# A change to a kernel

A Trainium2 kernel in Tile for eight cores. Each change is traced through the code before it is run; then its result is given, and at the end why.

## The inputs

From the reference program:

~~~python
D_MODEL = 1024
BATCH = 1
SEQ = 512
DEPTH = 1
MEM_LEN = 256
POOL_WIDTH = D_MODEL // 2
POOL_WINDOWS = (2, 4, 8, 16)
POOL_GROUPS = len(POOL_WINDOWS)
POOL_GROUP_WIDTH = POOL_WIDTH // POOL_GROUPS
DIFF_HEADS = 4
DIFF_HEAD_DIM = 64
DIFF_V_DIM = 2 * DIFF_HEAD_DIM
Q_WIDTH = DIFF_HEADS * 2 * DIFF_HEAD_DIM
ATTN_WIDTH = DIFF_HEADS * DIFF_V_DIM
MIX_WIDTH = POOL_WIDTH + ATTN_WIDTH
IN_PROJ_WIDTH = POOL_WIDTH + 2 * Q_WIDTH + ATTN_WIDTH + MIX_WIDTH
Q_BLOCK = 128
ROPE_THETA = 10000.0
CROSS_HEADS = 4
CROSS_HEAD_DIM = D_MODEL // CROSS_HEADS
D_FF = 4 * D_MODEL
NORM_EPS = 1e-6
NEG_BIG = -1e30
kernel_name = "hybrid_pool_diffattn_gated_block"
_drawn_inputs = setup_float32
def setup_float32(seed: int = 0) -> dict:
    key = jax.random.key(0)
    ks = jax.random.split(key, 24)
    f32 = jnp.float32
    def nrm(k, shape, scale):
        return jax.random.normal(k, shape, f32) * scale
    def gain(k, shape):
        return 1.0 + 0.02 * jax.random.normal(k, shape, f32)
    L = DEPTH
    return {
        "x": jax.random.normal(ks[0], (BATCH, SEQ, D_MODEL), f32),
        "mem": jax.random.normal(ks[1], (BATCH, MEM_LEN, D_MODEL), f32),
        "g_mix": gain(ks[2], (L, D_MODEL)),
        "w_in": nrm(ks[3], (L, D_MODEL, IN_PROJ_WIDTH), D_MODEL ** -0.5),
        "w_pool": nrm(ks[4], (L, POOL_GROUPS, POOL_GROUP_WIDTH, POOL_GROUP_WIDTH), POOL_GROUP_WIDTH ** -0.5),
        "pool_scale": gain(ks[5], (L, POOL_WIDTH)),
        "lambda_q1": nrm(ks[6], (L, DIFF_HEAD_DIM), 0.1),
        "lambda_k1": nrm(ks[7], (L, DIFF_HEAD_DIM), 0.1),
        "lambda_q2": nrm(ks[8], (L, DIFF_HEAD_DIM), 0.1),
        "lambda_k2": nrm(ks[9], (L, DIFF_HEAD_DIM), 0.1),
        "g_subln": gain(ks[10], (L, DIFF_V_DIM)),
        "w_out": nrm(ks[11], (L, MIX_WIDTH, D_MODEL), MIX_WIDTH ** -0.5),
        "g_cross": gain(ks[12], (L, D_MODEL)),
        "g_mem": gain(ks[13], (L, D_MODEL)),
        "w_cq": nrm(ks[14], (L, D_MODEL, D_MODEL), D_MODEL ** -0.5),
        "w_ckv": nrm(ks[15], (L, D_MODEL, 2 * D_MODEL), D_MODEL ** -0.5),
        "w_co": nrm(ks[16], (L, D_MODEL, D_MODEL), D_MODEL ** -0.5),
        "g_mlp": gain(ks[17], (L, D_MODEL)),
        "w_up": nrm(ks[18], (L, D_MODEL, D_FF), D_MODEL ** -0.5),
        "w_down": nrm(ks[19], (L, D_FF, D_MODEL), D_FF ** -0.5),
        "g_final": gain(ks[20], (D_MODEL,)),
    }
def setup_float32(seed=0):
    import zlib
    import numpy as np
    out = dict(_drawn_inputs(seed))
    spreads = {}
    factors = {'g_mix': 4.334,
     'pool_scale': 8.0,
     'lambda_q1': 6.903,
     'lambda_k2': 8.0,
     'g_subln': 24.222,
     'g_cross': 8.0,
     'g_mem': 8.0,
     'g_mlp': 12.853,
     'g_final': 8.795}
    for name, (base, spread) in spreads.items():
        noise = np.random.default_rng([zlib.crc32(name.encode()), seed]).standard_normal(out[name].shape)
        drawn = base * np.exp(spread * noise) if base else spread * noise
        out[name] = jnp.asarray(drawn.astype(out[name].dtype))
    for name, factor in factors.items():
        out[name] = (out[name] * factor).astype(out[name].dtype)
    return out
def setup_inputs():
    return {k: jnp.asarray(v).astype(jnp.bfloat16) for k, v in setup_float32(0).items()}
~~~

## The kernel

This version passes the check below.

~~~python
import numpy as np
import ml_dtypes
import concourse.bass as bass
from concourse import mybir
from concourse.libnrt import PhysicalAddress, get_dma_mask_from_physical, logical_to_physical_core_id
from concourse.kernels.custom_comms.operand import DstId, remote_transfer
BF = mybir.dt.bfloat16
F32 = mybir.dt.float32
F32R = mybir.dt.float32r
ACTF = mybir.ActivationFunctionType
ALU = mybir.AluOpType
AX = mybir.AxisListType
POOL_WINDOWS = (2, 4, 8, 16)
ARMS = 256
NEG = -1e30
def input_shard_spec():
    return {
        "mem": (None, "core_a", None),
        "w_out": (None, None, None),
        "w_up": (None, None, ("core_b", "hbm")),
        "w_down": (None, ("core_b", "hbm"), None),
    }
def _order(r):
    return [r, 3 - r, 1 - r, 2 + r]
def _tables():
    pk1 = np.zeros((128, 256), np.float32)
    pk1[:, :128] = np.eye(128)
    for m in range(128):
        base, off = m // 64 * 64, m % 64
        pk1[base + (off + 32) % 64, 128 + m] = 1.0
    rope = np.zeros((8, 128, 1024), np.float32)
    mask = np.zeros((8, 128, 384), np.float32)
    band = np.zeros((8, 128, 640), np.float32)
    inv = (10000.0 ** (-np.arange(0, 64, 2, dtype=np.float32) / 64)).astype(np.float32)
    i = np.arange(128)
    for pid in range(8):
        r, h = pid // 4, pid % 4
        order = _order(r)
        pos = np.concatenate([np.arange(b * 128, b * 128 + 128) for b in order]).astype(np.float32)
        ang = (pos[:, None] * inv[None, :]).astype(np.float32)
        cos, sin = np.cos(ang).T, np.sin(ang).T
        for q in range(4):
            rope[pid, 32 * q:32 * q + 32, :512] = cos
            rope[pid, 32 * q:32 * q + 32, 512:] = sin if q % 2 == 0 else -sin
        mask[pid, :, 0:128] = np.where(i[None, :] <= i[:, None], 0.0, NEG)
        mask[pid, :, 128:256] = NEG if r == 0 else 0.0
        mask[pid, :, 256:384] = NEG if r == 1 else 0.0
        w = POOL_WINDOWS[h]
        def blk(tb, sb):
            t = tb * 128 + i[:, None]
            s = sb * 128 + i[None, :]
            cnt = np.minimum(s + 1, w)
            m = np.where((t <= s) & (t > s - w), 1.0 / cnt, 0.0)
            return m - (t == s)
        b0, b1, b2, b3 = order
        z = np.zeros((128, 128))
        band[pid, :, 0:128] = blk(b0, b0)
        band[pid, :, 128:256] = blk(b2, b0) if b2 == b0 - 1 else z
        band[pid, :, 256:384] = blk(b1, b1)
        band[pid, :, 384:512] = blk(b0, b1) if b0 == b1 - 1 else z
        band[pid, :, 512:640] = blk(b3, b1) if b3 == b1 - 1 else z
    pair = np.zeros((128, 128), np.float32)
    for m in range(128):
        pair[m % 64, m] = 1.0
        pair[m % 64 + 64, m] = 1.0
    c = lambda a: a.astype(ml_dtypes.bfloat16)
    return c(pk1), rope, c(mask), band, pair
def _mask_engines(src, dst, taken, n):
    free = get_dma_mask_from_physical(src, dst) & ~taken
    es = [e for e in range(16) if free >> e & 1][:n]
    assert len(es) == n
    return sum(1 << e for e in es)
def _peers(arm):
    rank = arm.logical % 8
    base = arm.logical - rank
    phys = [logical_to_physical_core_id(base + k, arm.node_id_4 & 1, trn_type="TRN2") for k in range(8)]
    assert phys[rank] == arm.pa.phys
    return rank, phys
def _xfer(phys_src, phys_dst, engines, sem, src, dst):
    pa = PhysicalAddress.from_phys(phys_dst)
    return remote_transfer(
        dst_ids=[DstId(rid=pa.rid, pnc=pa.pnc)],
        dma_engine_mask=engines,
        remote_sem=sem.sem,
        src=src,
        dst=dst,
    )
def kernel(tc, ins, outs):
    nc = tc.nc
    out = outs[0]
    pk1_np, rope_np, mask_np, band_np, pair_np = _tables()
    pk1_d = nc.inline_tensor(pk1_np, name="pk1")
    rope_d = nc.inline_tensor(rope_np, name="ropet")
    mask_d = nc.inline_tensor(mask_np, name="maskt")
    band_d = nc.inline_tensor(band_np, name="bandt")
    pair_d = nc.inline_tensor(pair_np, name="pairt")
    x_d, mem_d = ins["x"], ins["mem"]
    win_d = ins["w_in"][0]
    pid = nc.sync.partition_id()
    gpid = nc.gpsimd.partition_id()
    h = pid % 4
    r = pid // 4
    EPS = 1e-6
    groups = [list(range(8))]
    pool_eng = [mybir.EngineType.Pool]
    import contextlib
    with contextlib.ExitStack() as st:
        sb = st.enter_context(tc.tile_pool(name="sb", bufs=1))
        wk_pool = st.enter_context(tc.tile_pool(name="wk", bufs=2))
        ps = st.enter_context(tc.tile_pool(name="ps", bufs=1, space=bass.MemoryType.PSUM))
        def big(name):
            return ps.tile([128, 512], F32, name=name, tag="big", bufs=5)
        def tpt(name, shape, dt=BF):
            return ps.tile(shape, dt, name=name, tag="tp", bufs=2)
        pk1 = sb.tile([128, 256], BF, name="pk1")
        nc.sync.dma_start(out=pk1[:], in_=pk1_d[:, :])
        ident, perm = pk1[:, 0:128], pk1[:, 128:256]
        gr = sb.tile([64, 128], BF, name="gr")
        nc.vector.memset(gr[:], 0.0)
        for k, nm in enumerate(("g_mix", "g_mem", "g_cross", "g_mlp")):
            nc.scalar.dma_start(out=gr[8 * k:8 * k + 8, :], in_=ins[nm].rearrange("o (c p) -> (o c) p", p=128))
        nc.sync.dma_start(out=gr[32:33, :], in_=ins["pool_scale"][:, bass.ds(h * 128, 128)])
        nc.scalar.dma_start(out=gr[33:34, :], in_=ins["g_subln"][:, :])
        order = [r, 3 - r, 1 - r, 2 + r]
        xt = sb.tile([128, 4, 1024], BF, name="xt", tag="xt")
        for p in range(4):
            nc.sync.dma_start(out=xt[:, p, :], in_=x_d[0, bass.ds(order[p] * 128, 128), :])
        wbf = sb.tile([128, 4, 8, 128], BF, name="wbf", tag="wbf")
        def win_slice(t, col):
            nc.sync.dma_start(out=t, in_=win_d[:, bass.ds(h * 128 + col, 128)].rearrange("(c p) f -> p c f", p=128))
        win_slice(wbf[:, 0], 1024)
        win_slice(wbf[:, 1], 512)
        rope = sb.tile([128, 1024], F32, name="rope", tag="rope")
        nc.sync.dma_start(out=rope[:], in_=rope_d[bass.ds(pid, 1), :, :].rearrange("o p f -> (o p) f"))
        maskt = sb.tile([128, 384], BF, name="maskt")
        nc.sync.dma_start(out=maskt[:], in_=mask_d[bass.ds(pid, 1), :, :].rearrange("o p f -> (o p) f"))
        win_slice(wbf[:, 2], 2560)
        win_slice(wbf[:, 3], 2048)
        wu = sb.tile([128, 8, 128], BF, name="wuu")
        win_slice(wu[:], 0)
        wv = sb.tile([128, 8, 128], BF, name="wvv")
        win_slice(wv[:], 1536)
        band = sb.tile([128, 640], F32R, name="band")
        nc.gpsimd.dma_start(out=band[:], in_=band_d[bass.ds(gpid, 1), :, :].rearrange("o p f -> (o p) f"))
        wpool = sb.tile([128, 128], BF, name="wpool")
        nc.sync.dma_start(out=wpool[:], in_=ins["w_pool"][0, bass.ds(h, 1), :, :].rearrange("o p f -> (o p) f"))
        wo = sb.tile([128, 2, 1024], BF, name="wo")
        for k in range(2):
            nc.sync.dma_start(out=wo[:, k, :], in_=ins["w_out"][0, bass.ds(h * 128 + 512 * k, 128), :])
        memt = sb.tile([128, 1024], BF, name="memt")
        nc.sync.dma_start(out=memt[:], in_=mem_d[0])
        wckv = sb.tile([128, 8, 512], BF, name="wckv", tag="wbf")
        for k in range(2):
            nc.sync.dma_start(out=wckv[:, :, 256 * k:256 * k + 256],
                              in_=ins["w_ckv"][0, :, bass.ds(h * 256 + 1024 * k, 256)].rearrange("(c p) f -> p c f", p=128))
        hl, hb, hr = pid % 2, (pid // 2) % 2, pid // 6
        xo = sb.tile([64, 1024], BF, name="xo")
        nc.sync.dma_start(out=xo[:], in_=x_d[0, bass.ds(nc.s_assert_within(hl * 64 + (r + hb * 3 - hr * 2) * 128, 0, 448, skip_runtime_bounds_check_because="the block index of eight core ids is 0, 3, 1 or 2"), 64), :])
        lamv = sb.tile([128, 4, 64], BF, name="lamv")
        for k, nm in enumerate(("lambda_q1", "lambda_k1", "lambda_q2", "lambda_k2")):
            nc.gpsimd.dma_start(out=lamv[:, k, :], in_=ins[nm][:, :].to_broadcast([128, 64]))
        pairm = sb.tile([128, 128], F32, name="pairm")
        wcq = sb.tile([128, 8, 1024], BF, name="wcq")
        wco = sb.tile([128, 8, 1024], BF, name="wco")
        wup = sb.tile([128, 8, 1024], BF, name="wup")
        for t, src in ((wcq, ins["w_cq"][0]), (wco, ins["w_co"][0]), (wup, ins["w_up"][0])):
            v = src.rearrange("(c p) f -> p c f", p=128)
            for k in range(0, 8, 4):
                nc.sync.dma_start(out=t[:, k:k + 4, :], in_=v[:, k:k + 4, :])
        nc.sync.dma_start(out=pairm[:], in_=pair_d[:, :])
        gfin = sb.tile([128, 512], BF, name="gfin")
        gf_d = ins["g_final"]
        for k in range(2):
            nc.sync.dma_start(out=gfin[64 * k:64 * k + 64, :],
                              in_=gf_d[512 * k:512 * k + 512].unsqueeze(0).to_broadcast([64, 512]))
        kvall = sb.tile([128, 8, 512], BF, name="kvall")
        r1 = sb.tile([128, 4, 512], BF, name="r1")
        h2 = sb.tile([128, 4, 8, 64], BF, name="h2")
        r3 = sb.tile([128, 4, 512], BF, name="r3")
        fin = sb.tile([128, 8, 512], BF, name="fin")
        cc = st.enter_context(tc.collective(
            replica_groups=groups, shared_outs=[kvall[:], r1[:], h2[:], r3[:], fin[:]], sems=7))
        s_kv, s_r1, s_h2, s_a, s_b, s_c, s_fin = cc.sems
        nc.scalar.preload_act_table_set("natural_log_exp_and_others")
        pkr = sb.tile([128, 256], F32R, name="pkr")
        nc.gpsimd.tensor_copy(pkr[:], pk1[:])
        ident_r, perm_r = pkr[:, 0:128], pkr[:, 128:256]
        def cast(eng, dst, w):
            (nc.scalar.copy if eng == "a" else nc.vector.tensor_copy if eng == "v" else nc.gpsimd.tensor_copy)(dst, w)
            return dst
        ones_f = sb.tile([128, 128], F32, name="ones_f")
        nc.vector.memset(ones_f[:], 1.0)
        ones_b = sb.tile([128, 1], BF, name="ones_b")
        nc.vector.memset(ones_b[:], 1.0)
        ident_f = sb.tile([128, 128], F32, name="ident_f")
        nc.gpsimd.tensor_copy(ident_f[:], ident)
        gps = tpt("gps", [128, 64])
        nc.tensor.transpose(gps[:], gr[:], ident[0:64, 0:64])
        gT = sb.tile([128, 64], F32, name="gT")
        nc.vector.tensor_copy(gT[:], gps[:])
        scl2 = sb.tile([128, 2], F32, name="scl2")
        nc.vector.tensor_scalar(scl2[:, 0:1], gT[:, 32:33], 1.0, None, op0=ALU.mult)
        nc.vector.tensor_scalar(scl2[:, 1:2], gT[:, 33:34], 0.8, None, op0=ALU.mult)
        def gcol(k, n):
            return gT[:, 8 * k:8 * k + 8].unsqueeze(2).to_broadcast([128, 8, n])
        eps_t = sb.tile([128, 1], F32, name="eps_t")
        nc.vector.memset(eps_t[:], EPS)
        def rsqrt(dst, v, scale):
            ln = wk_pool.tile([128, 4], F32, name="ln")
            n = dst.shape[1]
            nc.scalar.activation(ln[:, 0:n], v, ACTF.Ln, bias=eps_t[:], scale=scale)
            nc.scalar.activation(dst, ln[:, 0:n], ACTF.Exp, scale=-0.5)
        ss = sb.tile([128, 4], F32, name="ss")
        rs32 = sb.tile([128, 4], F32, name="rs32")
        rsn = sb.tile([128, 4], F32, name="rsn")
        rs4 = sb.tile([128, 4], F32, name="rs4")
        xT = sb.tile([128, 8, 512], F32R, name="xT", tag="xT")
        for p in range(4):
            junk = sb.tile([128, 1024], BF, name="junk", tag="junk")
            nc.scalar.activation(junk[:], xt[:, p, :], ACTF.Square, accum_out=ss[:, p:p + 1])
            tp = tpt(f"xtp{p}", [128, 8, 128])
            for c in range(8):
                nc.tensor.transpose(tp[:, c, :], xt[:, p, c * 128:c * 128 + 128], ident)
            nc.vector.tensor_tensor(xT[:, :, p * 128:p * 128 + 128], tp[:], gcol(0, 128), op=ALU.mult)
        rsqrt(rs32[:], ss[:], 1.0 / 1024)
        nc.vector.tensor_scalar(rs4[:], rs32[:], 0.125, None, op0=ALU.mult)
        nc.vector.tensor_scalar(rsn[:], rs32[:], -1.0, None, op0=ALU.mult)
        wkq = sb.tile([128, 2, 8, 128], F32R, name="wkq", tag="wkq")
        wk = cast("a", wkq[:, 0], wbf[:, 0])
        wq = cast("v", wkq[:, 1], wbf[:, 1])
        kps = big("kps")
        for c in range(8):
            nc.tensor.matmul(kps[:], wk[:, c, :], xT[:, c, :], start=(c == 0), stop=(c == 7))
        qps = big("qps")
        for c in range(8):
            nc.tensor.matmul(qps[:, 0:256], wq[:, c, :], xT[:, c, 0:256], start=(c == 0), stop=(c == 7))
        rb_ps = big("rb_ps")
        for p in range(4):
            dg = wk_pool.tile([128, 128], F32, name="dg")
            nc.vector.tensor_scalar(dg[:], ident_f[:], rs32[:, p:p + 1], None, op0=ALU.mult)
            nc.tensor.matmul(rb_ps[:, p * 128:p * 128 + 128], ones_f[:], dg[:], start=(p == 0), stop=(p == 3), skip_group_check=True)
        rbc = sb.tile([128, 512], F32, name="rbc")
        nc.scalar.copy(rbc[:], rb_ps[:])
        kCS = sb.tile([128, 2, 512], F32R, name="kCS", tag="kCS")
        kC, kS = kCS[:, 0], kCS[:, 1]
        nc.vector.tensor_tensor(kC, kps[:], rope[:, 0:512], op=ALU.mult)
        nc.vector.tensor_tensor(kS, kps[:], rope[:, 512:1024], op=ALU.mult)
        kr = big("kr")
        nc.tensor.matmul(kr[:], ident_r, kC, start=True, stop=False)
        nc.tensor.matmul(kr[:], perm_r, kS, start=False, stop=True)
        kT = sb.tile([128, 512], F32R, name="kT")
        nc.vector.tensor_tensor(kT[:], kr[:], rbc[:], op=ALU.mult)
        qC = sb.tile([128, 256], F32R, name="qC")
        qS = sb.tile([128, 256], F32R, name="qS")
        nc.vector.tensor_tensor(qC[:], qps[:, 0:256], rope[:, 0:256], op=ALU.mult)
        nc.vector.tensor_tensor(qS[:], qps[:, 0:256], rope[:, 512:768], op=ALU.mult)
        qr = big("qr")
        nc.tensor.matmul(qr[:, 0:256], ident_r, qC[:], start=True, stop=False)
        nc.tensor.matmul(qr[:, 0:256], perm_r, qS[:], start=False, stop=True)
        qT = sb.tile([128, 256], F32R, name="qT")
        nc.scalar.copy(qT[:], qr[:, 0:256])
        mx = sb.tile([128, 4], F32, name="mx")
        nb = sb.tile([128, 4], F32, name="nb")
        sm = sb.tile([128, 4], F32, name="sm")
        pA = [sb.tile([128, 256], BF, name=f"pA{c}") for c in range(2)]
        pB = [sb.tile([128, 512], BF, name=f"pB{c}") for c in range(2)]
        scB = [big(f"scB{c}") for c in range(2)]
        scA = [big(f"scA{c}") for c in range(2)]
        for c in range(2):
            lo = 64 * c
            nc.tensor.matmul(scB[c][:], qT[lo:lo + 64, 128:256], kT[lo:lo + 64, :], start=True, stop=False)
        for c in range(2):
            vB = scB[c][:].rearrange("p (a b k) -> p a b k", a=2, b=2)[:, :, 1, :]
            nc.tensor.matmul(vB, ident, bass_view_mask(maskt, 0, 2), start=False, stop=True)
        for c in range(2):
            lo = 64 * c
            kA = kT[lo:lo + 64, :].rearrange("p (a b k) -> p a b k", a=2, b=2)[:, :, 0, :]
            nc.tensor.matmul(scA[c][:, 0:256], qT[lo:lo + 64, 0:128], kA, start=True, stop=False)
        for c in range(2):
            nc.tensor.matmul(scA[c][:, 0:256], ident, maskt[:, 0:256], start=False, stop=True)
        for c in range(2):
            for s, src, dst, n in ((1, scB[c], pB[c], 512), (0, scA[c], pA[c], 256)):
                k = 2 * s + c
                nc.vector.tensor_reduce(mx[:, k:k + 1], src[:, 0:n], axis=AX.X, op=ALU.max)
                nc.vector.tensor_scalar(nb[:, k:k + 1], mx[:, k:k + 1], rs4[:, s:s + 1], -1.0, op0=ALU.mult, op1=ALU.mult)
                nc.scalar.activation(dst[:], src[:, 0:n], ACTF.Exp, bias=nb[:, k:k + 1], scale=rs4[:, s:s + 1],
                                     accum_out=sm[:, k:k + 1])
        lj = sb.tile([128, 2, 64], F32, name="lj")
        nc.vector.tensor_tensor(lj[:], lamv[:].rearrange("p (a b) d -> p a b d", b=2)[:, :, 0, :],
                                lamv[:].rearrange("p (a b) d -> p a b d", b=2)[:, :, 1, :], op=ALU.mult)
        ls = sb.tile([128, 2], F32, name="ls")
        nc.vector.tensor_reduce(ls[:], lj[:], axis=AX.X, op=ALU.add)
        le = sb.tile([128, 2], F32, name="le")
        nc.scalar.activation(le[:], ls[:], ACTF.Exp)
        lam = sb.tile([128, 1], F32, name="lam")
        nc.vector.tensor_tensor(lam[:], le[:, 0:1], le[:, 1:2], op=ALU.subtract)
        nlam = sb.tile([128, 1], F32, name="nlam")
        nc.vector.tensor_scalar(nlam[:], lam[:], 0.2, -1.0, op0=ALU.add, op1=ALU.mult)
        rec = sb.tile([128, 4], F32, name="rec")
        nc.vector.reciprocal(rec[:], sm[:])
        recl = sb.tile([128, 4], F32, name="recl")
        nc.vector.tensor_scalar(recl[:], rec[:], nlam[:], None, op0=ALU.mult)
        aA = sb.tile([128, 256], BF, name="aA")
        aB = sb.tile([128, 512], BF, name="aB")
        for s, pp, a in ((1, pB, aB), (0, pA, aA)):
            n = 512 if s else 256
            t = wk_pool.tile([128, 512], BF, name="at")
            nc.vector.tensor_scalar(t[:, 0:n], pp[1][:], recl[:, 2 * s + 1:2 * s + 2], None, op0=ALU.mult)
            nc.vector.scalar_tensor_tensor(a[:], pp[0][:], rec[:, 2 * s:2 * s + 1], t[:, 0:n], op0=ALU.mult, op1=ALU.add)
        gb = big("gb")
        for s in range(2):
            w = sb.tile([128, 8, 128], F32R, name=f"wg{s}", tag=f"wg{s}")
            cast("av"[s], w[:], wbf[:, 2 + s])
            for c in range(8):
                nc.tensor.matmul(gb[:, 256 * s:256 * s + 256], w[:, c, :], xT[:, c, 0:256], start=(c == 0 and s == 0),
                                 stop=(c == 7), skip_group_check=True)
        gt = sb.tile([128, 512], F32, name="gt")
        for s in range(2):
            nc.vector.scalar_tensor_tensor(gt[:, 256 * s:256 * s + 256], gb[:, 256 * s:256 * s + 256], -1.0, rbc[:, 0:256],
                                           op0=ALU.mult, op1=ALU.mult)
        nc.scalar.activation(gt[:], gt[:], ACTF.Exp)
        nc.vector.tensor_scalar(gt[:], gt[:], 1e30, 1.0, op0=ALU.min, op1=ALU.add)
        nc.scalar.activation(gt[:], gt[:], ACTF.Ln)
        nc.scalar.activation(gt[:], gt[:], ACTF.Exp, scale=-1.0)
        gaT, gpT = gt[:, 0:256], gt[:, 256:512]
        wuv = sb.tile([128, 8, 256], F32R, name="wuv")
        nc.gpsimd.tensor_copy(wuv[:, :, 0:128], wu[:])
        nc.scalar.copy(wuv[:, :, 128:256], wv[:])
        u = sb.tile([128, 4, 128], F32R, name="u")
        vv = sb.tile([128, 4, 128], BF, name="vv")
        for p2 in range(2):
            b = big(f"uvb{p2}")
            for q in range(2):
                p = 2 * p2 + q
                for c in range(8):
                    nc.tensor.matmul(b[:, 256 * q:256 * q + 256], xT[:, c, p * 128:p * 128 + 128], wuv[:, c, :],
                                     start=(c == 0 and q == 0), stop=(c == 7), skip_group_check=True)
            for q in range(2):
                p = 2 * p2 + q
                nc.scalar.mul(u[:, p, :], b[:, 256 * q:256 * q + 128], rs32[:, p:p + 1])
                nc.vector.tensor_scalar(vv[:, p, :], b[:, 256 * q + 128:256 * q + 256], rs32[:, p:p + 1], None, op0=ALU.mult)
        mixT = sb.tile([128, 2, 256], F32R, name="mixT")
        zb = big("zb")
        for k, (p, s) in enumerate(((0, 0), (2, 0), (1, 1), (0, 1), (3, 1))):
            nc.tensor.matmul(zb[:, 128 * s:128 * s + 128], u[:, p, :], band[:, 128 * k:128 * k + 128],
                             start=(k == 0), stop=(k in (1, 4)), skip_group_check=True)
        zT = sb.tile([128, 256], F32R, name="zT")
        nc.scalar.copy(zT[:], zb[:, 0:256])
        wpool_r = sb.tile([128, 128], F32R, name="wpool_r")
        cast("p", wpool_r[:], wpool[:])
        nc.tensor.matmul(zb[:, 256:512], wpool_r[:], zT[:], start=True, stop=True, skip_group_check=True)
        nc.vector.scalar_tensor_tensor(mixT[:, 0, :], zb[:, 256:512], scl2[:, 0:1], gpT, op0=ALU.mult, op1=ALU.mult)
        atp = tpt("atp", [128, 6, 128])
        for k in range(4):
            nc.tensor.transpose(atp[:, 2 + k, :], aB[:, 128 * k:128 * k + 128], ident)
        for k in range(2):
            nc.tensor.transpose(atp[:, k, :], aA[:, 128 * k:128 * k + 128], ident)
        aT = sb.tile([128, 6, 128], BF, name="aT")
        nc.scalar.copy(aT[:, 2:6, :], atp[:, 2:6, :])
        nc.vector.tensor_copy(aT[:, 0:2, :], atp[:, 0:2, :])
        ob = big("ob")
        for k in range(4):
            nc.tensor.matmul(ob[:, 128:256], aT[:, 2 + k, :], vv[:, k, :], start=(k == 0), stop=(k == 3), skip_group_check=True)
        for k, p in enumerate((0, 2)):
            nc.tensor.matmul(ob[:, 0:128], aT[:, k, :], vv[:, p, :], start=False, stop=(k == 1), skip_group_check=True)
        oss = sb.tile([128, 2], F32, name="oss")
        ors = sb.tile([128, 2], F32, name="ors")
        om = sb.tile([128, 256], F32R, name="om")
        for s in range(2):
            oj = sb.tile([128, 128], BF, name="oj", tag="junk")
            nc.scalar.activation(oj[:], ob[:, 128 * s:128 * s + 128], ACTF.Square, accum_out=oss[:, s:s + 1])
        rsqrt(ors[:], oss[:], 1.0 / 128)
        for s in range(2):
            nc.vector.tensor_scalar(om[:, 128 * s:128 * s + 128], ob[:, 128 * s:128 * s + 128], ors[:, s:s + 1], None, op0=ALU.mult)
        otp = tpt("otp", [128, 256], F32)
        for s in range(2):
            nc.tensor.matmul(otp[:, 128 * s:128 * s + 128], om[:, 128 * s:128 * s + 128], ident_r, start=(s == 0), stop=True, skip_group_check=True)
        nc.vector.scalar_tensor_tensor(mixT[:, 1, :], otp[:], scl2[:, 1:2], gaT, op0=ALU.mult, op1=ALU.mult)
        res = ps.tile([128, 8, 64], F32, name="res")
        for c in range(8):
            nc.tensor.matmul(res[:, c, :], xo[:, c * 128:c * 128 + 128], ident[0:64, 0:64],
                             start=(c == 0), stop=False, skip_group_check=True)
        wor = sb.tile([128, 2, 1024], F32R, name="wor", tag="xt")
        cast("p", wor[:], wo[:])
        wo = wor
        snd1 = sb.tile([128, 4, 8, 64], BF, name="snd1", tag="wg0")
        wb = [big(f"wb{k}") for k in range(4)]
        for k in range(2):
            for dc in range(8):
                nc.tensor.matmul(wb[dc // 2][:, (dc % 2) * 256:(dc % 2) * 256 + 256], wo[:, k, dc * 128:dc * 128 + 128],
                                 mixT[:, k, :], start=(k == 0 and dc % 2 == 0), stop=(k == 1), skip_group_check=True)
        for b in range(4):
            eng = nc.vector.tensor_copy if b % 2 == 0 else nc.scalar.copy
            eng(snd1[:, :, 2 * b:2 * b + 2, :].rearrange("p j c n -> p c j n"),
                wb[b][:].rearrange("p (c j n) -> p c j n", c=2, j=4))
        for arm in tc.SwitchCoreId(pool_eng, n=ARMS):
            rank, phys = _peers(arm)
            g, me = rank // 4 * 4, rank % 4
            tr, taken = [], 0
            for d in range(4):
                m = _mask_engines(phys[rank], phys[g + d], taken, 4)
                taken |= m
                tr.append(_xfer(phys[rank], phys[g + d], m, s_r1,
                                snd1[:, d, :, :].rearrange("p c n -> p (c n)"), r1[:, me, :]))
            cc.remote_dma_fused(tr)
        mss = sb.tile([128, 1], F32, name="mss")
        mj = sb.tile([128, 1024], BF, name="junk", tag="junk")
        nc.scalar.activation(mj[:], memt[:], ACTF.Square, accum_out=mss[:])
        mrs = sb.tile([128, 1], F32, name="mrs")
        rsqrt(mrs[:], mss[:], 1.0 / 1024)
        mtp = tpt("mtp", [128, 8, 128])
        for c in range(8):
            nc.tensor.transpose(mtp[:, c, :], memt[:, c * 128:c * 128 + 128], ident)
        memT = sb.tile([128, 8, 128], F32R, name="memT", tag="wg1")
        nc.vector.tensor_tensor(memT[:], mtp[:], gcol(1, 128), op=ALU.mult)
        memTb = sb.tile([128, 8, 128], BF, name="memTb")
        nc.vector.tensor_copy(memTb[:], memT[:])
        wck = sb.tile([128, 8, 256], F32R, name="wck", tag="wkq")
        nc.scalar.copy(wck[:, 0:4, :], wckv[:, 0:4, 0:256])
        nc.vector.tensor_copy(wck[:, 4:8, :], wckv[:, 4:8, 0:256])
        mb_ps = tpt("mb_ps", [128, 128], F32)
        mdg = sb.tile([128, 128], F32, name="mdg")
        nc.vector.tensor_scalar(mdg[:], ident_f[:], mrs[:], None, op0=ALU.mult)
        nc.tensor.matmul(mb_ps[:], ones_f[:], mdg[:], start=True, stop=True)
        mbc = sb.tile([128, 128], F32, name="mbc")
        nc.scalar.copy(mbc[:], mb_ps[:])
        kvb = big("kvb")
        for d in range(2):
            for c in range(8):
                nc.tensor.matmul(kvb[:, 128 * d:128 * d + 128], wck[:, c, 128 * d:128 * d + 128], memT[:, c, :],
                                 start=(c == 0 and d == 0), stop=(c == 7), skip_group_check=True)
        for c in range(8):
            nc.tensor.matmul(kvb[:, 256:512], memTb[:, c, :], wckv[:, c, 256:512], start=False, stop=(c == 7), skip_group_check=True)
        kvo = sb.tile([128, 512], BF, name="kvo")
        for d in range(2):
            nc.vector.tensor_tensor(kvo[:, 128 * d:128 * d + 128], kvb[:, 128 * d:128 * d + 128], mbc[:], op=ALU.mult)
        nc.scalar.mul(kvo[:, 256:512], kvb[:, 256:512], mrs[:])
        cc.remote_dma_broadcast_einops(kvall[:], kvo[:], remote_sem=s_kv, repeat="R p f -> S p R f")
        cc.wait_inc(s_kv, 16, acquire=[kvall[:]])
        cc.wait_inc(s_r1, 16, acquire=[r1[:]])
        resf = res[:].rearrange("p c n -> p (c n)")
        for j in range(4):
            nc.tensor.matmul(resf, ident, r1[:, j, :], start=False, stop=(j == 3), skip_group_check=True)
        def row_stat(tag):
            sq = sb.tile([128, 8, 64], BF, name="sq", tag="junk")
            nc.scalar.activation(sq[:], res[:], ACTF.Square)
            sp = tpt("sp" + tag, [128, 1], F32)
            for c in range(8):
                for q in range(2):
                    nc.tensor.matmul(sp[64 * q:64 * q + 64, :], sq[:, c, :], ones_b[:], start=(c == 0), stop=(c == 7),
                                     skip_group_check=True)
            return sp
        wdn = sb.tile([128, 8, 1024], BF, name="wdn", tag="xT")
        wdv = ins["w_down"][0].rearrange("(c p) f -> p c f", p=128)
        for k in range(0, 8, 4):
            nc.sync.dma_start(out=wdn[:, k:k + 4, :], in_=wdv[:, k:k + 4, :])
        x1g = sb.tile([128, 8, 64], BF, name="x1g")
        nc.vector.tensor_tensor(x1g[:], res[:], gcol(2, 64), op=ALU.mult)
        qcp = big("qcp")
        for dc in range(8):
            for k in range(8):
                nc.tensor.matmul(qcp[:, dc * 64:dc * 64 + 64], wcq[:, k, dc * 128:dc * 128 + 128], x1g[:, k, :],
                                 start=(dc == 0 and k == 0), stop=(k == 7), skip_group_check=True)
        qcT = sb.tile([128, 8, 64], BF, name="qcT")
        nc.vector.tensor_copy(qcT[:, 0:4, :].rearrange("p c n -> p (c n)"), qcp[:, 0:256])
        nc.scalar.copy(qcT[:, 4:8, :].rearrange("p c n -> p (c n)"), qcp[:, 256:512])
        sp1 = row_stat("1")
        cr2 = sb.tile([128, 1], F32, name="cr2")
        crr = sb.tile([128, 1], F32, name="crr")
        rsqrt(crr[:], sp1[:], 1.0 / 1024)
        nc.vector.tensor_scalar(cr2[:], crr[:], 1.0 / 16, None, op0=ALU.mult)
        csp = big("csp")
        for pr in range(2):
            for c in range(2):
                for hf in range(2):
                    hd = 2 * pr + hf
                    kv_k = kvall[:].rearrange("p (a q) f -> p a q f", a=2)[:, :, hd, 128 * c:128 * c + 128]
                    nc.tensor.matmul(csp[64 * hf:64 * hf + 64, 256 * pr:256 * pr + 256], qcT[:, 2 * hd + c, :], kv_k,
                                     start=(pr == 0 and c == 0), stop=(c == 1), skip_group_check=True)
        cmx = sb.tile([128, 2], F32, name="cmx")
        nc.vector.tensor_reduce(cmx[:], csp[:].rearrange("p (a m) -> p a m", a=2), axis=AX.X, op=ALU.max)
        cnb = sb.tile([128, 2], F32, name="cnb")
        nc.vector.tensor_scalar(cnb[:], cmx[:], cr2[:], -1.0, op0=ALU.mult, op1=ALU.mult)
        csm = sb.tile([128, 2], F32, name="csm")
        cp = sb.tile([128, 2, 256], BF, name="cp")
        crec = sb.tile([128, 2], F32, name="crec")
        cpn = sb.tile([128, 2, 256], BF, name="cpn")
        ctp = tpt("ctp", [128, 4, 128])
        cpT = sb.tile([128, 4, 128], BF, name="cpT")
        for pr in range(2):
            nc.scalar.activation(cp[:, pr, :], csp[:, 256 * pr:256 * pr + 256], ACTF.Exp, bias=cnb[:, pr:pr + 1],
                                 scale=cr2[:], accum_out=csm[:, pr:pr + 1])
            nc.vector.reciprocal(crec[:, pr:pr + 1], csm[:, pr:pr + 1])
            nc.vector.tensor_scalar(cpn[:, pr, :], cp[:, pr, :], crec[:, pr:pr + 1], None, op0=ALU.mult)
            for mh in range(2):
                nc.tensor.transpose(ctp[:, 2 * pr + mh, :], cpn[:, pr, 128 * mh:128 * mh + 128], ident)
            eng = nc.vector.tensor_copy if pr == 0 else nc.scalar.copy
            eng(cpT[:, 2 * pr:2 * pr + 2, :], ctp[:, 2 * pr:2 * pr + 2, :])
        ocp = big("ocp")
        for hd in range(4):
            pr, hf = hd // 2, hd % 2
            for d in range(2):
                ch = 2 * hd + d
                for mh in range(2):
                    nc.tensor.matmul(ocp[:, 64 * ch:64 * ch + 64], kvall[:, hd + 4 * mh, 256 + 128 * d:384 + 128 * d],
                                     cpT[:, 2 * pr + mh, 64 * hf:64 * hf + 64],
                                     start=(hd == 0 and d == 0 and mh == 0), stop=(mh == 1), skip_group_check=True)
        ocT = sb.tile([128, 8, 64], BF, name="ocT")
        nc.vector.tensor_copy(ocT[:, 0:4, :].rearrange("p c n -> p (c n)"), ocp[:, 0:256])
        nc.scalar.copy(ocT[:, 4:8, :].rearrange("p c n -> p (c n)"), ocp[:, 256:512])
        for dc in range(8):
            for k in range(8):
                nc.tensor.matmul(res[:, dc, :], wco[:, k, dc * 128:dc * 128 + 128], ocT[:, k, :],
                                 start=False, stop=(k == 7), skip_group_check=True)
        nc.vector.tensor_tensor(h2[:, 0, :, :], res[:], gcol(3, 64), op=ALU.mult)
        for arm in tc.SwitchCoreId(pool_eng, n=ARMS):
            rank, phys = _peers(arm)
            g, me = rank // 4 * 4, rank % 4
            tr, taken = [], 0
            for k in range(1, 4):
                d = (me + k) % 4
                m = _mask_engines(phys[rank], phys[g + d], taken, 5)
                taken |= m
                tr.append(_xfer(phys[rank], phys[g + d], m, s_h2,
                                h2[:, 0, :, :].rearrange("p c n -> p (c n)"),
                                h2[:, 4 - k, :, :].rearrange("p c n -> p (c n)")))
            cc.remote_dma_fused(tr)
        cc.wait_inc(s_h2, 15, acquire=[h2[:]])
        sp2 = row_stat("2")
        v2 = sb.tile([128, 1], F32, name="v2")
        r2 = sb.tile([128, 1], F32, name="r2")
        nc.vector.tensor_scalar(v2[:], sp2[:], 1.0 / 1024, EPS, op0=ALU.mult, op1=ALU.add)
        nc.vector.reciprocal(r2[:], v2[:])
        dg2 = sb.tile([128, 128], BF, name="dg2")
        nc.vector.tensor_scalar(dg2[:], ident, r2[:], None, op0=ALU.mult)
        x2b = sb.tile([128, 8, 64], BF, name="x2b")
        nc.scalar.copy(x2b[:], res[:])
        actT = sb.tile([128, 8, 256], BF, name="actT", tag="rope")
        for f2 in range(4):
            ub = big(f"ub{f2}")
            for q in range(2):
                fc = 2 * f2 + q
                for k in range(8):
                    nc.tensor.matmul(ub[:, 256 * q:256 * q + 256], wup[:, k, fc * 128:fc * 128 + 128], h2[:, :, k, :],
                                     start=(q == 0 and k == 0), stop=(k == 7), skip_group_check=True)
            rl = wk_pool.tile([128, 512], BF, name="rl")
            nc.scalar.activation(rl[:], ub[:], ACTF.Relu)
            nc.vector.tensor_tensor(actT[:, 2 * f2:2 * f2 + 2, :].rearrange("p a n -> p (a n)"), rl[:], rl[:], op=ALU.mult)
        snd3 = sb.tile([128, 3, 512], BF, name="snd3", tag="kCS")
        for s in (1, 2, 3, 0):
            db = big(f"db{s}")
            for fc in range(8):
                for c in range(2):
                    nc.tensor.matmul(db[64 * c:64 * c + 64, :], actT[:, fc, 64 * s:64 * s + 64], wdn[:, fc, 512 * c:512 * c + 512],
                                     start=(fc == 0), stop=(fc == 7), skip_group_check=True)
            if s == 0:
                nc.vector.tensor_copy(r3[:, 0, :], db[:])
                continue
            (nc.vector.tensor_copy if s % 2 else nc.scalar.copy)(snd3[:, s - 1, :], db[:])
            sem = (None, s_a, s_b, s_c)[s]
            for arm in tc.SwitchCoreId(pool_eng, n=ARMS):
                rank, phys = _peers(arm)
                g, me = rank // 4 * 4, rank % 4
                d = (me + s) % 4
                cc.remote_dma_fused([_xfer(phys[rank], phys[g + d], _mask_engines(phys[rank], phys[g + d], 0, 16), sem,
                                           snd3[:, s - 1, :], r3[:, 4 - s, :])])
        for sem, s in ((s_a, 3), (s_b, 2), (s_c, 1)):
            cc.wait_inc(sem, 16, acquire=[r3[:]])
        fb = big("fb")
        for c in range(8):
            hf, q = c // 4, c % 4
            nc.tensor.matmul(fb[64 * hf:64 * hf + 64, 128 * q:128 * q + 128], x2b[:, c, :], ident,
                             start=(q == 0), stop=False, skip_group_check=True)
        for s in (3, 2, 1, 0):
            nc.tensor.matmul(fb[:], dg2[:], r3[:, s, :], start=False, stop=(s == 0), skip_group_check=True)
        fj = sb.tile([128, 512], BF, name="fj", tag="junk")
        fss = sb.tile([128, 1], F32, name="fss")
        nc.scalar.activation(fj[:], fb[:], ACTF.Square, accum_out=fss[:])
        fsp = tpt("fsp", [128, 1], F32)
        nc.tensor.matmul(fsp[:], pairm[:], fss[:], start=True, stop=True)
        frs = sb.tile([128, 1], F32, name="frs")
        rsqrt(frs[:], fsp[:], 1.0 / 1024)
        fo = sb.tile([128, 512], BF, name="fo")
        nc.vector.scalar_tensor_tensor(fo[:], fb[:], frs[:], gfin[:], op0=ALU.mult, op1=ALU.mult)
        cc.remote_dma_broadcast_einops(fin[:], fo[:], remote_sem=s_fin, repeat="R p f -> S p R f")
        cc.wait_inc(s_fin, 16, acquire=[fin[:]])
        for src in range(8):
            rr, j = src // 4, src % 4
            row = _order(rr)[j // 2] * 128 + 64 * (j % 2)
            for c in range(2):
                eng = nc.sync if c == 0 else nc.scalar
                eng.dma_start(out=out[0, row:row + 64, 512 * c:512 * c + 512], in_=fin[64 * c:64 * c + 64, src, :])
def bass_view_mask(maskt, a, b):
    return maskt[:].rearrange("p (a k) -> p a k", a=3)[:, a:b + 1:b - a, :]
~~~

## The check

Each version is built for the chip and then run in the instruction-level simulator with its race detector on. The run must end, and the outputs must be finite and agree with the reference within bounds. A version can fail by a data race, a semaphore race, a deadlock, NaN or inf, wrong values, a read of memory that it has not written, or a refusal by the build. The simulator fills memory that was never written with NaN and refuses most reads of bytes that still belong to an earlier tile. Tile gives a tile its slot at its first write; tiles of one tag take their slots in the order in which the code first writes them, while other ready work may be reordered; a deadlock over slots is found when the kernel is built. The race detector takes semaphore waits and drains, with what follows from them, as order. Queue order serves between TensorE's matmuls and transposes, except in the row-tile case below; on another engine it does not order a compute instruction's write after an earlier compute instruction's read, whatever the distance. It also counts as data races, when nothing orders them, two engines on one PSUM bank and 32-partition quadrant, reads included; two matmuls from different row tiles of one tiling mode into one bank and quadrant; and two Pool instructions in which different Q7 cores both read or both write the same 16 partitions, the cores being counted from each operand's start partition. A wait on an engine's compute instruction covers its earlier compute instructions. Most reads of SBUF or PSUM bytes last written under another tensor's name are refused, padding included.

## Change 1, to the kernel above

~~~diff
--- before.py
+++ after.py
@@ -112,15 +112,17 @@
             return ps.tile([128, 512], F32, name=name, tag="big", bufs=5)
         def tpt(name, shape, dt=BF):
             return ps.tile(shape, dt, name=name, tag="tp", bufs=2)
-        pk1 = sb.tile([128, 256], BF, name="pk1")
-        nc.sync.dma_start(out=pk1[:], in_=pk1_d[:, :])
-        ident, perm = pk1[:, 0:128], pk1[:, 128:256]
         gr = sb.tile([64, 128], BF, name="gr")
         nc.vector.memset(gr[:], 0.0)
-        for k, nm in enumerate(("g_mix", "g_mem", "g_cross", "g_mlp")):
-            nc.scalar.dma_start(out=gr[8 * k:8 * k + 8, :], in_=ins[nm].rearrange("o (c p) -> (o c) p", p=128))
-        nc.sync.dma_start(out=gr[32:33, :], in_=ins["pool_scale"][:, bass.ds(h * 128, 128)])
-        nc.scalar.dma_start(out=gr[33:34, :], in_=ins["g_subln"][:, :])
+        pk1 = sb.tile([128, 256], BF, name="pk1")
+        nc.scalar.dma_start(out=gr[0:8, :], in_=ins["g_mix"].rearrange("o (c p) -> (o c) p", p=128))
+        nc.scalar.dma_start(out=pk1[:], in_=pk1_d[:, :])
+        ident, perm = pk1[:, 0:128], pk1[:, 128:256]
+        for k, nm in enumerate(("g_mem", "g_cross", "g_mlp")):
+            nc.scalar.dma_start(out=gr[8 * k + 8:8 * k + 16, :], in_=ins[nm].rearrange("o (c p) -> (o c) p", p=128))
+        sr = sb.tile([2, 128], BF, name="sr")
+        nc.gpsimd.dma_start(out=sr[0:1, :], in_=ins["pool_scale"][:, bass.ds((gpid % 4) * 128, 128)])
+        nc.gpsimd.dma_start(out=sr[1:2, :], in_=ins["g_subln"][:, :])
         order = [r, 3 - r, 1 - r, 2 + r]
         xt = sb.tile([128, 4, 1024], BF, name="xt", tag="xt")
         for p in range(4):
@@ -176,7 +178,7 @@
         kvall = sb.tile([128, 8, 512], BF, name="kvall")
         r1 = sb.tile([128, 4, 512], BF, name="r1")
         h2 = sb.tile([128, 4, 8, 64], BF, name="h2")
-        r3 = sb.tile([128, 4, 512], BF, name="r3")
+        r3 = sb.tile([128, 3, 512], BF, name="r3")
         fin = sb.tile([128, 8, 512], BF, name="fin")
         cc = st.enter_context(tc.collective(
             replica_groups=groups, shared_outs=[kvall[:], r1[:], h2[:], r3[:], fin[:]], sems=7))
@@ -199,8 +201,10 @@
         gT = sb.tile([128, 64], F32, name="gT")
         nc.vector.tensor_copy(gT[:], gps[:])
         scl2 = sb.tile([128, 2], F32, name="scl2")
-        nc.vector.tensor_scalar(scl2[:, 0:1], gT[:, 32:33], 1.0, None, op0=ALU.mult)
-        nc.vector.tensor_scalar(scl2[:, 1:2], gT[:, 33:34], 0.8, None, op0=ALU.mult)
+        sps = tpt("sps", [128, 2])
+        nc.tensor.transpose(sps[:], sr[:], ident[0:2, 0:2])
+        nc.vector.tensor_scalar(scl2[:, 0:1], sps[:, 0:1], 1.0, None, op0=ALU.mult)
+        nc.vector.tensor_scalar(scl2[:, 1:2], sps[:, 1:2], 0.8, None, op0=ALU.mult)
         def gcol(k, n):
             return gT[:, 8 * k:8 * k + 8].unsqueeze(2).to_broadcast([128, 8, n])
         eps_t = sb.tile([128, 1], F32, name="eps_t")
@@ -226,8 +230,8 @@
         nc.vector.tensor_scalar(rs4[:], rs32[:], 0.125, None, op0=ALU.mult)
         nc.vector.tensor_scalar(rsn[:], rs32[:], -1.0, None, op0=ALU.mult)
         wkq = sb.tile([128, 2, 8, 128], F32R, name="wkq", tag="wkq")
-        wk = cast("a", wkq[:, 0], wbf[:, 0])
-        wq = cast("v", wkq[:, 1], wbf[:, 1])
+        wk = cast("p", wkq[:, 0], wbf[:, 0])
+        wq = cast("p", wkq[:, 1], wbf[:, 1])
         kps = big("kps")
         for c in range(8):
             nc.tensor.matmul(kps[:], wk[:, c, :], xT[:, c, :], start=(c == 0), stop=(c == 7))
@@ -310,7 +314,7 @@
         gb = big("gb")
         for s in range(2):
             w = sb.tile([128, 8, 128], F32R, name=f"wg{s}", tag=f"wg{s}")
-            cast("av"[s], w[:], wbf[:, 2 + s])
+            cast("p", w[:], wbf[:, 2 + s])
             for c in range(8):
                 nc.tensor.matmul(gb[:, 256 * s:256 * s + 256], w[:, c, :], xT[:, c, 0:256], start=(c == 0 and s == 0),
                                  stop=(c == 7), skip_group_check=True)
@@ -325,7 +329,7 @@
         gaT, gpT = gt[:, 0:256], gt[:, 256:512]
         wuv = sb.tile([128, 8, 256], F32R, name="wuv")
         nc.gpsimd.tensor_copy(wuv[:, :, 0:128], wu[:])
-        nc.scalar.copy(wuv[:, :, 128:256], wv[:])
+        nc.gpsimd.tensor_copy(wuv[:, :, 128:256], wv[:])
         u = sb.tile([128, 4, 128], F32R, name="u")
         vv = sb.tile([128, 4, 128], BF, name="vv")
         for p2 in range(2):
@@ -531,10 +535,17 @@
         r2 = sb.tile([128, 1], F32, name="r2")
         nc.vector.tensor_scalar(v2[:], sp2[:], 1.0 / 1024, EPS, op0=ALU.mult, op1=ALU.add)
         nc.vector.reciprocal(r2[:], v2[:])
-        dg2 = sb.tile([128, 128], BF, name="dg2")
-        nc.vector.tensor_scalar(dg2[:], ident, r2[:], None, op0=ALU.mult)
+        r2s = sb.tile([128, 1], F32, name="r2s")
+        nc.vector.tensor_scalar(r2s[:], r2[:], r2[:], 1.0 / 1024, op0=ALU.mult, op1=ALU.mult)
         x2b = sb.tile([128, 8, 64], BF, name="x2b")
         nc.scalar.copy(x2b[:], res[:])
+        xrp = big("xrp")
+        for c in range(8):
+            hf, q = c // 4, c % 4
+            nc.tensor.matmul(xrp[64 * hf:64 * hf + 64, 128 * q:128 * q + 128], x2b[:, c, :], ident,
+                             start=(q == 0), stop=True, skip_group_check=True)
+        x2v = sb.tile([128, 512], BF, name="x2v")
+        nc.scalar.mul(x2v[:], xrp[:], v2[:])
         actT = sb.tile([128, 8, 256], BF, name="actT", tag="rope")
         for f2 in range(4):
             ub = big(f"ub{f2}")
@@ -549,12 +560,13 @@
         snd3 = sb.tile([128, 3, 512], BF, name="snd3", tag="kCS")
         for s in (1, 2, 3, 0):
             db = big(f"db{s}")
+            if s == 0:
+                nc.tensor.matmul(db[:], ident, x2v[:], start=True, stop=False, skip_group_check=True)
             for fc in range(8):
                 for c in range(2):
                     nc.tensor.matmul(db[64 * c:64 * c + 64, :], actT[:, fc, 64 * s:64 * s + 64], wdn[:, fc, 512 * c:512 * c + 512],
-                                     start=(fc == 0), stop=(fc == 7), skip_group_check=True)
+                                     start=(fc == 0 and s > 0), stop=(fc == 7 and s > 0), skip_group_check=True)
             if s == 0:
-                nc.vector.tensor_copy(r3[:, 0, :], db[:])
                 continue
             (nc.vector.tensor_copy if s % 2 else nc.scalar.copy)(snd3[:, s - 1, :], db[:])
             sem = (None, s_a, s_b, s_c)[s]
@@ -563,32 +575,33 @@
                 g, me = rank // 4 * 4, rank % 4
                 d = (me + s) % 4
                 cc.remote_dma_fused([_xfer(phys[rank], phys[g + d], _mask_engines(phys[rank], phys[g + d], 0, 16), sem,
-                                           snd3[:, s - 1, :], r3[:, 4 - s, :])])
-        for sem, s in ((s_a, 3), (s_b, 2), (s_c, 1)):
-            cc.wait_inc(sem, 16, acquire=[r3[:]])
-        fb = big("fb")
-        for c in range(8):
-            hf, q = c // 4, c % 4
-            nc.tensor.matmul(fb[64 * hf:64 * hf + 64, 128 * q:128 * q + 128], x2b[:, c, :], ident,
-                             start=(q == 0), stop=False, skip_group_check=True)
-        for s in (3, 2, 1, 0):
-            nc.tensor.matmul(fb[:], dg2[:], r3[:, s, :], start=False, stop=(s == 0), skip_group_check=True)
+                                           snd3[:, s - 1, :], r3[:, 3 - s, :])])
+        for sem, s in ((s_a, 2), (s_b, 1), (s_c, 0)):
+            cc.wait_inc(sem, 16, acquire=[r3[:, s, :]])
+            nc.tensor.matmul(db[:], ident, r3[:, s, :], start=False, stop=(s == 0), skip_group_check=True)
+        fb = db
         fj = sb.tile([128, 512], BF, name="fj", tag="junk")
         fss = sb.tile([128, 1], F32, name="fss")
         nc.scalar.activation(fj[:], fb[:], ACTF.Square, accum_out=fss[:])
         fsp = tpt("fsp", [128, 1], F32)
         nc.tensor.matmul(fsp[:], pairm[:], fss[:], start=True, stop=True)
         frs = sb.tile([128, 1], F32, name="frs")
-        rsqrt(frs[:], fsp[:], 1.0 / 1024)
+        rsqrt(frs[:], fsp[:], r2s[:])
+        frr = sb.tile([128, 1], F32, name="frr")
+        nc.vector.tensor_scalar(frr[:], frs[:], r2[:], None, op0=ALU.mult)
         fo = sb.tile([128, 512], BF, name="fo")
-        nc.vector.scalar_tensor_tensor(fo[:], fb[:], frs[:], gfin[:], op0=ALU.mult, op1=ALU.mult)
-        cc.remote_dma_broadcast_einops(fin[:], fo[:], remote_sem=s_fin, repeat="R p f -> S p R f")
-        cc.wait_inc(s_fin, 16, acquire=[fin[:]])
-        for src in range(8):
-            rr, j = src // 4, src % 4
-            row = _order(rr)[j // 2] * 128 + 64 * (j % 2)
-            for c in range(2):
-                eng = nc.sync if c == 0 else nc.scalar
-                eng.dma_start(out=out[0, row:row + 64, 512 * c:512 * c + 512], in_=fin[64 * c:64 * c + 64, src, :])
+        nc.vector.scalar_tensor_tensor(fo[:], fb[:], frr[:], gfin[:], op0=ALU.mult, op1=ALU.mult)
+        for arm in tc.SwitchCoreId(pool_eng, n=ARMS):
+            rank, phys = _peers(arm)
+            rr, j = rank // 4, rank % 4
+            slot = _order(rr)[j // 2] * 2 + j % 2
+            near = rank < 4
+            cc.remote_dma_fused([_xfer(phys[rank], phys[0], _mask_engines(phys[rank], phys[0], 0, 16 if near else 8), s_fin,
+                                       fo[:], fin[:, slot, :])])
+            if rank == 0:
+                cc.wait_inc(s_fin, 4 * 16 + 4 * 8, acquire=[fin[:]])
+        for c in range(2):
+            eng = nc.sync if c == 0 else nc.scalar
+            eng.dma_start(out=out[0, :, 512 * c:512 * c + 512].rearrange("(s n) f -> n s f", n=64), in_=fin[64 * c:64 * c + 64, :, :])
 def bass_view_mask(maskt, a, b):
     return maskt[:].rearrange("p (a k) -> p a k", a=3)[:, a:b + 1:b - a, :]
~~~

### Trace

1. Diff, in order.
 - `pk1` moves to the scalar DMA queue. `gr` rows 32 and 33 are no longer loaded. A new `sr` [2,128] bf16 is loaded from the gpsimd queue.
 - `r3` shrinks from 4 slots to 3.
 - `sps` is a new PSUM tile of tag `tp`, and `scl2` reads it.
 - The casts of `wkq`, `wg0`, `wg1` and half of `wuv` move to Pool.
 - `dg2` goes. `r2s`, `xrp` (tag `big`) and `x2v` come.
 - `db0` is seeded with `x2v` and left open. `fb` becomes `db`, and the received parts are added to it by `ident`.
 - `rsqrt` takes `r2s[:]` as its scale, and `frr` is new.
 - The last broadcast becomes a send to `phys[0]` only, with a wait of 96 on `s_fin` in rank 0's arm. The output DMAs are two instead of sixteen.

2. Constants. Is any row of `gr` unwritten? `nc.vector.memset(gr[:], 0.0)` covers all 64, and rows 0..31 are loaded by `gr[0:8]` and by `gr[8k+8:8k+16]` for k=0,1,2, that is 8..15, 16..23 and 24..31. `gcol` reads only columns 0..31 of `gT`. Both rows of `sr` are written by the two gpsimd DMAs, the first at `(gpid % 4) * 128`, the same h as before.

3. `nc.tensor.transpose(sps[:], sr[:], ident[0:2, 0:2])` has K=2, M=128 and two bf16 columns. Could the 2-byte transpose misplace an element? The Trainium skill says such a transpose writes pairs as one aligned 4-byte word, so a run of two from the tile's start lands right. `sps[:, 1:2]` is read 2 bytes into a word; the skill allows VectorE reads of PSUM at element alignment. Tag `tp` is written in the order gps, sps, xtp0, and the readers of gps and sps depend on nothing later. No slot cycle.

4. Pool casts. Operands are SBUF bf16 in and float32r out, a form already used for `pkr` and `wor`. All start at partition 0, so core k touches 16k..16k+15 in every operand and no two cores share partitions. `wkq[:, 0]` and `wkq[:, 1]` are disjoint, as are the halves of `wuv`. The later tenants `wck`, `snd1` and `memT` are first written after the casts in code order, and Tile releases the slots after the matmul readers.

5. `x2v`. For c=0, hf=0, q=0, start clears quadrants 0 and 1 of the `xrp` bank; c=1..3 write columns 128..511 of the same rows; c=4 starts quadrants 2 and 3; c=7 ends at columns 384..511. All 128×512 are written. `nc.scalar.mul(x2v[:], xrp[:], v2[:])` scales row 64*hf+n by v2 at that row, and `row_stat` put token n on both 64q+n. So x2v = x2·v2 in the layout of `db`.

6. Accumulation in `db0`. `nc.tensor.matmul(db[:], ident, x2v[:], start=True, stop=False...)` writes 128 partitions by 512 columns, so every bit of the bank is set. The sixteen matmuls with s=0 have `start=(fc == 0 and s > 0)`, False, and add on both halves. For s=1,2,3 the condition reduces to fc==0 as before. All have K=128, so there are no different row tiles. The three `ident` matmuls add. `db` after the loop is the s=0 tile because the order is (1, 2, 3, 0).

7. Big slots. The order is xrp, ub0..ub3, db1, db2, db3, db0, with 5 slots: db1 takes xrp's after the `x2v` read, and db0 waits for ub2's `Relu`. Nothing after db0 asks for a slot, so holding it open blocks nobody. Banks are 5 + 2 + 1 = 8.

8. Exchange indices. s=1 writes `r3[:, 2]` with s_a, s=2 writes `r3[:, 1]` with s_b, s=3 writes `r3[:, 0]` with s_c. The waits are (s_a,2), (s_b,1), (s_c,0), each 16 increments from one sender on 16 engines. Each acquire names the slice that the next matmul reads. Is the removed own part `r3[:, 0]` missing from the sum? No, it stays in PSUM in fp32.

9. Algebra. Old: fb = x2 + r2·S, since relu squared carries r2. New: db = v2·x2 + S, and r2·db is the old fb because r2 = 1/v2. The mean square is r2²·Σdb²/1024; `r2s` = r2·r2/1024 is the scale of Ln, with the same eps. `frr` = frs·r2 multiplies db. `pairm` sums rows n and n+64, one token, and r2s is equal on both. ScalarE accepts a per-partition scale with a pointer bias.

10. Last exchange. Rank 5: rr=1, j=1, `_order(1)` = [1,2,0,3], slot = 1*2+1 = 3, old row 128+64 = 192 = 64*3. Rank 0: slot 0. Rank 7: order[1]=2, slot 5, old row 320. The ranks cover slots 0..7 once each. `"(s n) f -> n s f", n=64` puts slot s at rows 64s..64s+63, matching `fin[64c:64c+64, :, :]` in shape [64,8,512].

11. Count on `s_fin`. In `s_r1`, four senders with four engines meet 16; in `s_h2`, three with five meet 15; so one per engine. Here 4·16 + 4·8 = 96, the constant. All must arrive, so no other mix meets it. Whether eight engines are free from ranks 4..7 to `phys[0]` hangs on `get_dma_mask_from_physical`, which is not printed.

12. Does the output read follow the wait on core 0? `acquire=[fin[:]]` is recorded inside the switch; the two DMAs read `fin` after it, so Tile orders them behind the Pool block. Whether `wait_inc` is accepted inside an arm is not shown.

13. Cores 1..7: who writes `fin` there? No line does. They skip the wait and still issue both output DMAs, so they copy never-written SBUF into their own `out`. No arithmetic uses it. The result depends on whether outputs of cores other than 0 are compared, or whether a plain DMA of unwritten bytes is refused; the printed lines do not settle that. `if rank == 0:` together with `phys[0]` makes core 0 the sole holder of the full result.

14. Space. Growth is `sr` 256, `x2v` 1024 and two small columns; removed are 1024 of `r3` and 256 of `dg2`. The net is a few bytes plus padding. The large and mid-size tiles sum to about 207,600 bytes, so roughly 5.2 KiB remains below 208 KiB before the statistics columns.

15. Weighing. Indices, counts, algebra and PSUM bits all close. The riskiest new access is the read of `fin` on cores 1..7; on core 0 it is closed by `cc.wait_inc(s_fin, 4 * 16 + 4 * 8, acquire=[fin[:]])`. Should the other cores' copies count, the failure would be NaN or a read of unwritten memory. The forecast is a pass, with that doubt kept.

Verdict before the run: it passes the check (chance of passing: 66 in 100).

### Result

The version read memory that it had not written, or went out of bounds.

~~~text
concourse.bass_interp.WorkerFailure: Worker process crashed during simulation: 6 (exit code 1), 7 (exit code 1)
Worker 6 raised RuntimeError: Attempt to read data for sbuf tensor fin_173 (id: 31) accessed memory that's uninitialized
(The other workers' errors are in this exception's `raised`, and on stderr.)
~~~

## Trying a fix

Step 13 found it: workers 6 and 7 stop on an uninitialized read of `fin_173`, set off by `phys[0]` as sole destination. A repair has to fill `fin` on every core; the broadcast does, whereas confining the copies to core 0 would leave seven `out` tensors unwritten.

~~~diff
--- before.py
+++ after.py
@@ -592,16 +592,11 @@
         fo = sb.tile([128, 512], BF, name="fo")
         nc.vector.scalar_tensor_tensor(fo[:], fb[:], frr[:], gfin[:], op0=ALU.mult, op1=ALU.mult)
-        for arm in tc.SwitchCoreId(pool_eng, n=ARMS):
-            rank, phys = _peers(arm)
-            rr, j = rank // 4, rank % 4
-            slot = _order(rr)[j // 2] * 2 + j % 2
-            near = rank < 4
-            cc.remote_dma_fused([_xfer(phys[rank], phys[0], _mask_engines(phys[rank], phys[0], 0, 16 if near else 8), s_fin,
-                                       fo[:], fin[:, slot, :])])
-            if rank == 0:
-                cc.wait_inc(s_fin, 4 * 16 + 4 * 8, acquire=[fin[:]])
-        for c in range(2):
-            eng = nc.sync if c == 0 else nc.scalar
-            eng.dma_start(out=out[0, :, 512 * c:512 * c + 512].rearrange("(s n) f -> n s f", n=64), in_=fin[64 * c:64 * c + 64, :, :])
+        cc.remote_dma_broadcast_einops(fin[:], fo[:], remote_sem=s_fin, repeat="R p f -> S p R f")
+        cc.wait_inc(s_fin, 16, acquire=[fin[:]])
+        for a, n, row in ((0, 2, 0), (2, 2, 384), (4, 4, 128)):
+            for c in range(2):
+                eng = nc.sync if c == 0 else nc.scalar
+                eng.dma_start(out=out[0, row:row + 64 * n, 512 * c:512 * c + 512].rearrange("(s n) f -> n s f", n=64),
+                              in_=fin[64 * c:64 * c + 64, a:a + n, :])
 def bass_view_mask(maskt, a, b):
     return maskt[:].rearrange("p (a k) -> p a k", a=3)[:, a:b + 1:b - a, :]
~~~

Eight senders add 2 each on every receiver, so the count of 16 covers all eight slots of `fin` before the copies. Slots now follow the sender's rank: 0 and 1 go to row 0, 2 and 3 to row 384, 4 to 7 to row 128, which covers 512 rows once. No tile grows. The remaining risk is a fault the early stop hid, in values or ordering of the open `db` sum or the Pool casts; the trace closes these, so a pass is likely. Chance of passing: 85 in 100.

The patched version passed the check.

The try says that workers 6 and 7 both stop on that read; the printed message gives it for worker 6 only, and of worker 7 just that it crashed. The run confirms that filling `fin` on all eight cores ends the refusal and that the rank-order slots reach the right rows; it was not run on a chip. The patch cures the fault but gives up the send to core 0 only: the broadcast returns, and six output copies replace the change's two. That a repair "has to fill `fin` on every core" is not shown: reads guarded by rank were not tried.

## Why change 1 failed

The deciding rule is the check's: a plain DMA's read of unwritten SBUF fails, on whichever core it happens. Before the change `cc.remote_dma_broadcast_einops(fin[:], fo[:], ...)` protected the output DMAs, since each core received all eight slots and then read them.

No wait helps: `cc.wait_inc` only holds dependents for a count, and the count padded at the join brings no data. On a chip (not run) cores 1 to 7 would likely copy stale bytes into their own `out`.

The trace in hindsight. Step 13 reached the exact place but left open "whether a plain DMA of unwritten bytes is refused", and step 15 forecast a pass. The check's own text had settled it: a version fails by "a read of memory that it has not written", with no exception for DMAs or for particular cores. The read was certain on every schedule, since neither output `dma_start` is guarded by rank. Whether the other cores' outputs are compared did not matter to the verdict.

Step 13 also says that those cores "skip the wait". `cc.wait_inc` executes nothing at its place; an access to `fin` after the join waits for the largest count announced over the arms, and the join pads the arms that announced none. Step 12's ordering "behind the Pool block" rests on the same mechanism: the read of `fin` waits for that count. Step 2 asked whether every row of `gr` and `sr` is written before it is read, and found that it is; the same question put to `fin` on cores 1 to 7 has the opposite answer.

The patched version passed with the rest of the change in place, so steps 5 to 9, on the open `db` sum, the exchange indices and the algebra, hold in their conclusions.

To carry over. When a broadcast into a buffer is replaced by a send to one core, check every core that still reads the buffer afterwards: if no local write or arriving transfer fills it there, the simulator refuses most reads of it, a plain DMA's included, even when that core's output does not matter.
